# A change to a kernel

A Trainium2 kernel in raw Bass. Each change is traced through the code before it is run; then its result is given, and at the end why.

## The inputs

From the reference program:

~~~python
D_MODEL = 1024
BATCH = 1
SEQ = 512
DEPTH = 2
N_GROUPS = 4
GROUP = D_MODEL // N_GROUPS
CHUNK = 64
HGRN_HEADS = 4
GLA_HEADS = 4
GLA_KEY = GROUP // (2 * GLA_HEADS)
GLA_GATE_RANK = 16
GLA_GATE_NORM = 16.0
RWKV_HEADS = 4
RWKV_HEAD = GROUP // RWKV_HEADS
RWKV_DECAY_RANK = 64
RWKV_A_RANK = 64
RWKV_V_RANK = 32
RWKV_GATE_RANK = 160
RWKV_LNX_EPS = 64e-5
RET_HEADS = 4
RET_KEY = GROUP // RET_HEADS
ROPE_BASE = 10000.0
HGRN_COLS = (GROUP, GROUP, GROUP, GROUP)
GLA_COLS = (GLA_HEADS * GLA_KEY, GLA_HEADS * GLA_KEY, GROUP, GLA_GATE_RANK, GROUP)
RWKV_COLS = (GROUP, GROUP, GROUP, RWKV_DECAY_RANK, RWKV_A_RANK, RWKV_GATE_RANK)
RET_COLS = (GROUP, GROUP, GROUP, GROUP)
MIXER_COLS = (sum(HGRN_COLS), sum(GLA_COLS), sum(RWKV_COLS), sum(RET_COLS))
IN_COLS = sum(MIXER_COLS)
FFN_DENSE = 2816
N_EXPERTS = 8
TOP_K = 2
FFN_EXPERT = 1408
N_DENSE = (DEPTH + 1) // 2
N_MOE = DEPTH // 2
DN_ALPHA = (2.0 * DEPTH) ** 0.25
DN_BETA = (8.0 * DEPTH) ** -0.25
DEPTH_2 = 1
def setup_inputs(seed=0):
    out = dict(first_inputs(seed))
    for name, value in second_inputs(seed + 1).items():
        if name != "x":
            out[name + "_2"] = value
    return out
def setup_inputs(seed=0):
    import zlib
    import numpy as np
    out = dict(_drawn_inputs(seed))
    spreads = {}
    factors = {'hgrn_lb_logits': 2.89,
     'hgrn_norm_g': 21.505,
     'gla_gate_b': 3.937,
     'gla_norm_g': 18.705,
     'rwkv_w2': 3.565,
     'rwkv_a0': 3.14,
     'rwkv_k_k': 8.0,
     'rwkv_k_a': 5.276,
     'rwkv_r_k': 4.347,
     'rwkv_lnx_g': 28.781,
     'rwkv_lnx_b': 8.0,
     'rwkv_v0': 61.192,
     'conv_b_2': 2.984,
     'b_rg_2': 40.306,
     'b_ig_2': 22.272,
     'sinks_2': 4.179,
     'ffn2_post_g_2': 3.734,
     'rwkv_v1': 8.0,
     'rwkv_v2': 8.0}
    for name, (base, spread) in spreads.items():
        noise = np.random.default_rng([zlib.crc32(name.encode()), seed]).standard_normal(out[name].shape)
        drawn = base * np.exp(spread * noise) if base else spread * noise
        out[name] = jnp.asarray(drawn.astype(out[name].dtype))
    for name, factor in factors.items():
        out[name] = (out[name] * factor).astype(out[name].dtype)
    return out
~~~

## The kernel

This version passes the check below. Parts that the changes do not touch are left out, as marked.

~~~python
import numpy as np
import concourse.bass as bass
from concourse import mybir
F32 = mybir.dt.float32
I32 = mybir.dt.int32
U32 = mybir.dt.uint32
ACT = mybir.ActivationFunctionType
ALU = mybir.AluOpType
AX = mybir.AxisListType
P = 128
SEQ = 512
D = 1024
# ... lines 13 to 15 left out
GROUP = 256
NHEAD = 4
HD = 64
# ... lines 19 to 28 left out
HQ, HF, GQ, GK, RR, RK, RV, RWA, RG, RQ, RKK = 0, 2, 4, 5, 6, 8, 10, 12, 13, 15, 17
# ... lines 30 to 32 left out
IN_PIECES = [[(0, 256)], [(256, 256)], [(512, 256)], [(768, 256)], [(1024, 256)], [(1280, 256)], [(1552, 256)],
             [(1808, 256)], [(2064, 256)], [(2320, 256)], [(2576, 256)], [(2832, 32), (1536, 96)], [(2864, 256)], [(3120, 256)], [(3376, 256)], [(3632, 256)]]
IN_UNITS = [two_tiles(HQ), two_tiles(HF), [("T", 0, 0, 256)], [("T", 256, 0, 256)], two_tiles(GQ),
            [("T", 512, 0, 256)], [("T", 768, 0, 256)], two_tiles(RR), two_tiles(RK), two_tiles(RV),
# ... lines 37 to 42 left out
IN2_UNITS = [two_tiles(2 * i) for i in range(7)] + [[("T", 0, 0, 128)]]
OUT_PIECES = [[(256 * i, 256)] for i in range(4)]
OUT_UNITS = [[("T", 256 * i, 0, 256)] for i in range(4)]
QH = 8
PRE1, PRE_MIX, PRE2, G_OUT, CONV_W, CONV_B, B_RG, B_IG, LAM = 0, 8, 16, 24, 32, 48, 52, 56, 60
TOKW = 1536
PAR = {}
# ... lines 50 to 55 stand in the diff
HT0 = TOK0 + TT * TOKW
ARENA = 44672
WSP0 = 2 * DT * SEQ
assert TOK0 + TT * TOKW == SCR and WSP0 + PSPL * 2 * DT * PW <= FT0 - D and HT0 + PRAW * DT * PW <= ARENA
# ... lines 60 to 84 left out
NCF = sum(n for _, n in CF.values())
# ... lines 86 to 93 left out
class Signal:
    def __init__(self, nc, name):
        self.sem, self.base, self.sent = nc.alloc_semaphore(name), 0, 0
    def up(self, n=1, times=1):
        self.sent += n * times
        return self.sem, n
    def at(self, n):
        return self.sem, self.base + n
class Steps:
    def __init__(self, eng, count):
        self.eng, self.count = eng, count
    def __call__(self, ins):
        ins.then_inc(*self.count.up())
    def wait(self):
        self.eng.wait_ge(*self.count.at(self.count.sent))
    def link(self, ins):
        self(ins)
        self.wait()
# ... lines 112 to 117 stand in the diff
            off = self.placed if at is None else at + self.arena_at
            if at is None:
                self.placed += (n + 7) // 8 * 8
            return nc.alloc_sbuf_tensor_at(name, [P, n], dt, offset=base + 4 * off)[:, :]
# ... lines 122 to 124 left out
        self.PAR = place("par_sb", 2 * NPAR + 12)
        self.SM = place("small", P)
# ... lines 127 to 152 left out
    def sig(self, name):
        if name not in self.counts:
            self.counts[name] = Signal(self.nc, name)
        return self.counts[name]
    def close(self):
        for s in self.counts.values():
            s.base, s.sent = s.base + s.sent, 0
    def cf(self, name):
        a, n = CF[name]
        return self.CF[:, a:a + n]
    def par(self, l, name, i=0):
        a = PAR[name][0] + l * NPAR + i
        return self.PAR[:, a:a + 1]
    def bank(self, b, n=HALF):
        return self.PS[:, b * HALF:b * HALF + n]
    def first_units(self, gate, up, kind="ffn", n=2):
# ... lines 169 to 174 left out
    def stage_ffn(self, passes, gate_w, up_w, down_w):
        nc, H, XR, HID, TMP = self.nc, self.H, self.XR, self.HID, self.TMP
        GSPL, DSPL, GRAW, DRAW = self.GSPL, self.DSPL, self.GRAW, self.DRAW
# ... lines 178 to 182 left out
        G, N = passes * FU, passes * 2 * FU
# ... lines 184 to 332 left out
    def ft(self, i, n=1):
        return self.A[:, FT0 + i * SEQ:FT0 + (i + n) * SEQ]
    def tok(self, col, n=GROUP):
        return self.area(TOK0, TT, TOKW)[:, :, col:col + n]
    def stage_load(self, ahead):
        nc, ap = self.nc, self.ap
        loaded = self.sig("inputs_loaded")
        with nc.Block() as block:
            @block.sync
            def _(sp):
                sp.dma_start(self.H, ap["x"][0].rearrange("(t p) d -> p t d", p=P)).then_inc(*loaded.up(16))
                sp.dma_start(self.CF[:, :], ap["const_f"]).then_inc(*loaded.up(16))
                sp.dma_start(self.PAR[:, 0:2 * NPAR], ap["par"]).then_inc(*loaded.up(16))
# ... lines 346 to 350 left out
            def _(act):
                for n in ("gate_up_hi_ready", "down_hi_ready", "silu_done", "hidden_hi_ready", "scatter_matrix_ready", "tokens_hi_ready", "outputs_hi_ready"):
# ... lines 353 to 358 stand in the diff
            def _(pe):
                for n in ("gate_up_products", "down_products", "pick_turned", "gathered", "scattered"):
                    pe.sem_inc(*self.sig("moe_" + n).up(8))
        self.close()
    def stage_to_feature(self, src, dst, scale=None, src_factor=None, split=None, ahead=None):
        nc, PS = self.nc, self.PS
        turned, moved, parts, read = self.sig("turned_to_feature"), self.sig("feature_tile_copied"), self.sig("feature_tile_split"), self.sig("source_scaled")
        ident = self.cf("ident")
        with nc.Block() as block:
            @block.sync
            def _(sp):
                if ahead is not None:
                    ahead(sp)
            @block.tensor
            def _(pe):
                for k in range(DT):
                    for t in range(TT):
                        mm = nc.tensor.transpose(PS[:, k * HALF + t * P:k * HALF + (t + 1) * P], src[:, t, k * P:(k + 1) * P], ident)
                    mm.then_inc(*turned.up())
            @block.scalar
            def _(act):
                for k in range(DT):
                    act.wait_ge(*turned.at(k + 1))
                    if split is not None:
                        nc.scalar.activation(split[:, 0, k, :], self.bank(k), ACT.Copy, scale=1.0 if scale is None else scale(k)).then_inc(*parts.up())
                    elif k % 2 == 0:
                        nc.scalar.activation(dst[:, k, :], self.bank(k), ACT.Copy, scale=1.0 if scale is None else scale(k)).then_inc(*moved.up())
            @block.vector
            def _(dve):
                for k in range(DT):
# ... lines 389 to 392 left out
                    elif k % 2 == 1:
# ... lines 394 to 396 left out
                        else:
                            nc.vector.tensor_scalar(dst[:, k, :], self.bank(k), scale(k), None, ALU.mult).then_inc(*moved.up())
# ... lines 399 to 402 left out
        self.close()
    def load_piece(self, sp, w, pieces, raw_at, p):
        width, at = sum(n for _, n in pieces[p]), 0
        raw = self.area(raw_at, PRAW, DT * PW)[:, p % PRAW, 0:DT * width].rearrange("p (k c) -> p k c", k=DT)
        for c, n in pieces[p]:
            sp.dma_start(raw[:, :, at:at + n], w[:, c:c + n].rearrange("(k p) c -> p k c", p=P)).then_inc(*self.sig(f"w_piece_loaded{p % PRAW}").up(16))
# ... lines 409 to 415 stand in the diff
        copied = [self.sig("projection_copied_act"), self.sig("projection_copied_dve")]
# ... lines 417 to 424 stand in the diff
            def _(sp):
                for p in range(PRAW, len(pieces)):
                    sp.wait_ge(*hi.at(p - PRAW + 1))
                    sp.wait_ge(*lo.at(p - PRAW + 1))
# ... lines 429 to 436 stand in the diff
                    kind, _, c, n = u
                    if j == 0 or flat[j - 1][0] != p:
                        pe.wait_ge(*hi.at(p + 1))
                        pe.wait_ge(*lo.at(p + 1))
                    if j >= 8:
                        pe.wait_ge(*copied[turn(j)].at(nth(j - 8)))
                    ws = [WSPL[p % PSPL][:, s, 0:DT * width[p]].rearrange("p (k c) -> p k c", k=DT)[:, :, c:c + n] for s in range(2)]
                    for part in range(parts):
                        per = DT // parts
                        for k in range(part * per, (part + 1) * per):
                            first, last = k == part * per, k == (part + 1) * per - 1
                            if kind == "F":
# ... lines 449 to 457 left out
                    if j + 1 == len(flat) or flat[j + 1][0] != p:
                        pe.wait_ge(*done.at(j + 1))
                        pe.sem_inc(*used.up())
            @block.scalar
            def _(act):
                j = 0
                for p in range(len(pieces) + 1):
                    if p < len(pieces):
                        act.wait_ge(*loaded[p % PRAW].at(dmas(p)))
                        if p >= PSPL:
# ... lines 468 to 477 stand in the diff
                for p in range(len(pieces) + 1):
                    if p < len(pieces):
                        dve.wait_ge(*hi.at(p + 1))
# ... lines 481 to 498 stand in the diff
        step = self.sig("dve_steps")
        q, f = self.ft(HQ, 2), self.ft(HF, 2)
        lb, om = SM[:, 64:66], SM[:, 66:68]
        a0, a1 = PAR["lb0"][0] + l * NPAR, PAR["lb1"][0] + l * NPAR
# ... lines 503 to 527 left out
    def stage_gla_gates(self, l, g, x):
        nc, ap = self.nc, self.ap
        loaded, mm_done, x_ready, log_done, step = (self.sig(n) for n in (
# ... lines 531 to 533 left out
        astep = self.sig("act_steps")
        with nc.Block() as block:
            @block.sync
            def _(sp):
                sp.dma_start(w2, ap["gla_gate_w2"][l]).then_inc(*loaded.up(16))
            @block.tensor
            def _(pe):
                pe.wait_ge(*loaded.at(16))
                nc.tensor.matmul(self.bank(0), w2, self.ft(LOW)[GLR_ROW:GLR_ROW + 16, :], start=True, stop=True).then_inc(*mm_done.up())
# ... lines 543 to 554 left out
            def _(act):
                s = Steps(act, astep)
                act.wait_ge(*x_ready.at(1))
                s.link(nc.scalar.activation(g, x, ACT.Abs))
                s.link(nc.scalar.activation(g, g, ACT.Exp, scale=-1.0))
                nc.scalar.activation(g, g, ACT.Ln, bias=1.0).then_inc(*log_done.up())
# ... lines 561 to 569 left out
        step, astep, diff, exps, qk, mms, taken, cleared, bare, sums = (self.sig(n) for n in (
            "dve_steps", "act_steps", "decay_difference", "decay_factor", "decayed_qk_ready", "score_products", "scores_taken", "scores_cleared",
            "bare_queries_ready", "decay_sums"))
# ... lines 573 to 652 left out
    def stage_state(self, S, Qc, KD, DEC, V, T, kd, O, KT, Z):
        nc, PS = self.nc, self.PS
        turned, kt_ready, out_mm, z_mm, z_ready, o_ready, step = (self.sig(n) for n in (
            "key_turned", "key_token_major_ready", "chunk_output_products", "state_products", "state_ready", "chunk_output_ready", "dve_steps"))
        hpt = P // kd
        N = hpt * HD
        s_v = S.rearrange("p (n i) -> p n i", i=P)
        with nc.Block() as block:
# ... lines 661 to 683 left out
            def _(dve):
# ... lines 685 to 687 left out
                for c in range(TT - 1):
                    dve.wait_ge(*z_mm.at(c + 1))
                    z = Z[:, c, :].rearrange("p (j n) -> p j n", n=N)
                    own = (self.HSUM if kd == HD else self.GMASK).unsqueeze(1).broadcast_to([P, T, N])
# ... lines 692 to 701 left out
            def _(act):
                for c in range(TT):
                    act.wait_ge(*out_mm.at(c + 1))
                    nc.scalar.activation(O[:, c, :], self.bank(4 + c, GROUP), ACT.Copy).then_inc(*o_ready.up())
        self.close()
    def stage_head_norm(self, O, SQ, gate, out, eps, center=False, gain=None, bias=None, bonus=None, silu_gate=True):
        nc, SM = self.nc, self.SM
        step, var_ready, root_ready, gate_ready = self.sig("dve_steps"), self.sig("head_variance_ready"), self.sig("head_root_ready"), self.sig("head_gate_ready")
        N = TT * NHEAD
# ... lines 711 to 715 left out
        with nc.Block() as block:
# ... lines 717 to 740 left out
            def _(act):
                if silu_gate:
                    nc.scalar.activation(gate, gate, ACT.Silu).then_inc(*gate_ready.up())
                act.wait_ge(*var_ready.at(1))
                nc.scalar.activation(var, var, ACT.Sqrt).then_inc(*root_ready.up())
# ... lines 746 to 768 stand in the diff
                for i, x in enumerate((q, k)):
                    for j in range(2):
                        mm = nc.tensor.matmul(self.bank(2 * i + j), self.SWAP, x[:, j * SEQ:(j + 1) * SEQ], start=True, stop=True)
                mm.then_inc(*swapped.up())
                pe.wait_ge(*rotated.at(1))
                for c in range(TT):
                    for h in range(NHEAD):
# ... lines 776 to 802 stand in the diff
                    s.link(nc.vector.tensor_tensor(t3(x), t3(x), bc(cs), ALU.mult))
                    if i == 0:
                        s.link(nc.vector.tensor_tensor(x, x, tmp, ALU.add))
                s.link(nc.vector.tensor_tensor(k, k, tmp, ALU.add))
                nc.vector.tensor_scalar(k, k, HD ** -0.5, None, ALU.mult).then_inc(*rotated.up())
                dve.wait_ge(*rotated.at(1))
# ... lines 809 to 820 left out
    RW_AT, RW_BT, RW_KT, RW_VT = 4096, 5120, 6144, 7168
    RW_M, RW_MAK, RW_MRB, RW_MRK = 8192, 10240, 12288, 14336
    RW_T, RW_U, RW_X, RW_PT = 16384, 18432, FT0, FT0 + 2048
    RW_SMALL = HT0 + DT * SEQ
    RW_Z = 20480
    RW_C, RW_LR, RW_KK, RW_G, RW_T1, RW_T2 = (TOK0 + 1024 * i for i in range(6))
# ... lines 827 to 837 stand in the diff
        g2a, g2b = self.area(self.RW_T + 256, 256), self.area(self.RW_T + 512, 256)
# ... lines 839 to 847 left out
        with nc.Block() as block:
# ... lines 849 to 856 left out
                    sp.dma_start(v2, ap["rwkv_v2"][l - 1]).then_inc(*loaded.up(16))
# ... lines 858 to 871 stand in the diff
                nc.vector.tensor_tensor(t1, kk, kk, ALU.mult).then_inc(*kk_sq.up())
                s.link(nc.vector.memset(rst, 1.0))
                s.link(nc.vector.memset(chunk(rst)[:, :, 0:1], 0.0))
                dve.wait_ge(*gates.at(4))
# ... lines 876 to 879 left out
                nc.vector.tensor_tensor(t2, c, t2, ALU.subtract).then_inc(*cum_ready.up())
# ... lines 881 to 903 left out
                dve.wait_ge(*exps.at(3))
# ... lines 905 to 909 left out
                for j in range(2):
                    s(nc.vector.scalar_tensor_tensor(two(r)[j], two(r)[j], self.par(l, "r_k", j), two(k)[j], ALU.mult, ALU.mult))
# ... lines 912 to 918 stand in the diff
                act.wait_ge(*mms.at(1))
                for j in range(2):
                    nc.scalar.activation(two(t2)[j], self.bank(j), ACT.Sigmoid, bias=self.par(l, "w0", j)).then_inc(*gates.up())
                for j in range(2):
                    nc.scalar.activation(two(a)[j], self.bank(2 + j), ACT.Sigmoid, bias=self.par(l, "a0", j)).then_inc(*gates.up())
                s(nc.scalar.activation(gt, PS[:, 4 * HALF:6 * HALF], ACT.Copy))
                if l > 0:
                    act.wait_ge(*v_mm.at(2))
                    for j in range(2):
                        nc.scalar.activation(two(At)[j], self.bank(2 + j), ACT.Sigmoid, bias=self.par(l, "v0", j)).then_inc(*v_cp.up())
# ... lines 929 to 936 left out
            def _(pe):
# ... lines 938 to 951 left out
                if l > 0:
                    pe.wait_ge(*gates.at(4))
                    for j in range(2):
                        mm = nc.tensor.matmul(self.bank(0)[0:32, :], v1[:, j, :], two(v)[j], start=j == 0, stop=j == 1)
                    mm.then_inc(*v_mm.up())
                    pe.wait_ge(*v_cp.at(1))
                    for j in range(2):
                        mm = nc.tensor.matmul(self.bank(2 + j), v2[:, j * P:(j + 1) * P], t32, start=True, stop=True)
                    mm.then_inc(*v_mm.up())
        self.close()
# ... lines 962 to 968 stand in the diff
        pairs = [(Bt, Am, self.RW_M, STRICT), (Kt, Am, self.RW_MAK, STRICT), (Bt, Rm, self.RW_MRB, INCL), (Kt, Rm, self.RW_MRK, INCL)]
        turns = [(At, self.RW_AT), (Bt, self.RW_BT), (Kt, self.RW_KT), (v, self.RW_VT)]
        n3 = lambda x: x.rearrange("p (n i) -> p n i", i=P)
        bonus = self.area(self.RW_SMALL + 16, 16)
        with nc.Block() as block:
            @block.gpsimd
            def _(pool):
                for i, o in enumerate((self.RW_M, self.RW_MAK, self.RW_MRB, self.RW_MRK)):
                    nc.gpsimd.memset(self.area(o, 2048), 0.0).then_inc(*cleared.up())
            @block.tensor
            def _(pe):
# ... lines 980 to 987 left out
                def turn(i):
                    for c in range(TT):
                        for j in range(2):
                            o = 2048 + i % 2 * 1024 + c * GROUP + j * P
                            mm = nc.tensor.transpose(PS[:, o:o + P], turns[i][0][:, j * SEQ + c * P:j * SEQ + (c + 1) * P], self.cf("ident"))
                    mm.then_inc(*turned.up())
# ... lines 994 to 1010 left out
            def _(dve):
                for x, src in ((Am, At), (Rm, Rt)):
                    for i in range(2):
                        own, other = slice(i * HD, (i + 1) * HD), slice((1 - i) * HD, (2 - i) * HD)
# ... lines 1015 to 1021 left out
                U = n3(self.area(self.RW_U, 2048))
# ... lines 1023 to 1026 left out
            def _(act):
                for i, (_, o) in enumerate(turns):
                    act.wait_ge(*turned.at(i + 1))
                    nc.scalar.activation(self.area(o, 1024), PS[:, 2048 + i % 2 * 1024:3072 + i % 2 * 1024], ACT.Copy).then_inc(*copied.up())
                act.wait_ge(*turned.at(5))
                nc.scalar.activation(bonus, PS[:, 2048:2064], ACT.Copy).then_inc(*copied.up())
        self.close()
    def stage_rwkv_solve(self):
# ... lines 1035 to 1037 left out
        M, T, U, X = (self.area(o, NHEAD, TT, P) for o in (self.RW_M, self.RW_T, self.RW_U, self.RW_X))
# ... lines 1039 to 1064 left out
            def _(act):
                for l in range(1, LEVELS):
                    for h in range(NHEAD):
                        act.wait_ge(*x_mm.at((l - 1) * NHEAD + h + 1))
                        nc.scalar.activation(X[:, h, :, :], b3(h), ACT.Copy).then_inc(*x_ready.up())
# ... lines 1070 to 1083 left out
    def stage_rwkv_scan(self):
        nc, PS = self.nc, self.PS
        pre_mm, y_ready, p_ready, u0_mm, u0_ready, sa_mm, sa_ready, z_mm, z_ready, o_mm, o_ready, step = (self.sig(n) for n in (
            "rwkv_precomputed", "rwkv_y_ready", "rwkv_p_ready", "rwkv_u0_products", "rwkv_u0_ready", "rwkv_sa_products", "rwkv_sa_ready",
            "state_products", "state_ready", "chunk_output_products", "chunk_output_ready", "dve_steps"))
        U = self.area(self.RW_U, NHEAD, TT, P)
# ... lines 1090 to 1095 left out
        rows = lambda h: slice((h % 2) * HD, (h % 2) * HD + HD)
# ... lines 1097 to 1164 left out
            def _(act):
                act.wait_ge(*pre_mm.at(1))
                nc.scalar.activation(PT, PS[:, 1024:2048], ACT.Copy).then_inc(*p_ready.up())
                for c in range(TT):
                    act.wait_ge(*o_mm.at(c + 1))
                    nc.scalar.activation(O[:, c, :], self.bank(c, GROUP), ACT.Copy).then_inc(*o_ready.up())
# ... lines 1171 to 1175 left out
        self.stage_stream(w, OUT_PIECES, OUT_UNITS, FT0, copy_out, engines=1)
# ... lines 1177 to 1180 left out
        loaded, var_ready, root_ready, step, normed = (self.sig(n) for n in ("gain_rows_loaded", "variance_ready", "root_ready", "dve_steps", "rows_normed"))
        with nc.Block() as block:
            @block.sync
            def _(sp):
                sp.dma_start(G, row_g.partition_broadcast(P)).then_inc(*loaded.up(16))
                sp.dma_start(Bb, row_b.partition_broadcast(P)).then_inc(*loaded.up(16))
# ... lines 1187 to 1205 left out
            def _(act):
                act.wait_ge(*var_ready.at(1))
                nc.scalar.activation(rs, rs, ACT.Sqrt).then_inc(*root_ready.up())
        self.close()
    def stage_router(self, router):
        nc, SM = self.nc, self.SM
# ... lines 1212 to 1214 left out
        gates = SM[:, 0:32].rearrange("p (t e) -> p t e", e=8)
        loaded, mms, centred, exped, step = (self.sig(n) for n in ("router_loaded", "router_products", "router_centred", "router_exped", "dve_steps"))
# ... lines 1217 to 1219 left out
            def _(sp):
                sp.dma_start(rw, router.rearrange("(k p) e -> p k e", p=P)).then_inc(*loaded.up(16))
            @block.tensor
            def _(pe):
                pe.wait_ge(*loaded.at(16))
                for t in range(TT):
                    for k in range(DT):
                        mm = nc.tensor.matmul(self.PS[:, t * 8:(t + 1) * 8], self.HT[:, k, t * P:(t + 1) * P], rw[:, k, :], start=k == 0, stop=k == DT - 1)
                mm.then_inc(*mms.up())
# ... lines 1229 to 1255 left out
            def _(act):
                act.wait_ge(*centred.at(1))
                nc.scalar.activation(pr, lg, ACT.Exp).then_inc(*exped.up())
        self.close()
    def block_one(self):
# ... lines 1261 to 1267 left out
        row = lambda i: self.area(FT0 - 1024 + i * GROUP, GROUP)
        pieces_in = lambda l: self.first_pieces(ap["w_in"][l], IN_PIECES, HT0)
        self.stage_load(pieces_in(0))
# ... lines 1271 to 1277 stand in the diff
            self.stage_head_norm(O, SQ, self.tok(256), ygrp(0), RMS_EPS, gain=row(0))
            self.stage_gla_gates(l, g1, x1)
            self.stage_decay_scores(self.ft(GQ), self.ft(GK), g1, 1, 32, S, Qc[:, 0:SEQ], KD[:, 0:SEQ], DEC[:, 0:4], 0)
            self.stage_state(S, Qc, KD, DEC, self.tok(512), 1, 32, O, KT[:, 0:SEQ].rearrange("p (c n) -> p c n", n=P), Z)
            self.stage_head_norm(O, SQ, self.tok(768), ygrp(1), RMS_EPS, gain=row(1))
            self.stage_retention_scores(S, Qc, KD, DEC, 0)
            self.stage_state(S, Qc, KD, DEC, self.tok(1024), 2, HD, O, KT.rearrange("p (c n) -> p c n", n=GROUP), Z)
# ... lines 1285 to 1307 left out
            self.stage_layer_norm(rows[l * 5 + 2], rows[l * 5 + 3])
            if l == 0:
                self.stage_to_feature(self.H, None, split=self.XR, ahead=pieces_in(1))
    def stage_slots(self, ahead):
        nc, H, HR, SM = self.nc, self.H, self.HR, self.SM
        sel, selc, tri, ones = self.area(SLOT_TMP, TT, 8), self.area(SLOT_TMP + 32, TT, 8), self.area(SLOT_TMP + 64, P), self.area(SLOT_TMP + 192, P)
# ... lines 1314 to 1320 stand in the diff
            def _(sp):
                sp.dma_start(self.IOTA, self.ap["slot_iota"].partition_broadcast(P)).then_inc(*iota_in.up(16))
                ahead(sp)
                sp.wait_ge(*iota_in.at(16))
            @block.scalar
            def _(act):
                nc.scalar.activation(HR[:, 0], H, ACT.Copy).then_inc(*rounded.up())
# ... lines 1328 to 1352 left out
            def _(pe):
                pe.wait_ge(*ready.at(1))
                flat = lambda x: x.rearrange("p t e -> p (t e)")
                nc.tensor.matmul(self.bank(0, 32), tri, flat(sel), start=True, stop=False)
                nc.tensor.matmul(self.bank(0, 32), ones, flat(selc), start=False, stop=True)
                nc.tensor.matmul(self.bank(1, 8), ones, tot, start=True, stop=True).then_inc(*mms.up())
        self.close()
    def stage_moe(self, gate_w, up_w, down_w):
        nc, H, HR, HID, TMP, XE, PSEL, PT, YE = self.nc, self.H, self.HR, self.HIDS, self.TMP, self.XE, self.PSEL, self.PT, self.YE
        GSPL, DSPL, GRAW, DRAW, SM = self.GSPL, self.DSPL, self.GRAW, self.DRAW, self.SM
        N, E, DU = CAP, N_EXPERTS, 2 * FU
        gates = SM[:, 0:32].rearrange("p (t e) -> p t e", e=8)
# ... lines 1365 to 1376 left out
        def before(f, L):
# ... lines 1378 to 1625 left out
        loaded, copied = self.sig("inputs_loaded"), self.sig("residual_added")
        with nc.Block() as block:
            @block.sync
            def _(sp):
                sp.dma_start(self.PAR[:, 0:64], ap["par2"]).then_inc(*loaded.up(16))
                sp.wait_ge(*loaded.at(16))
            @block.vector
            def _(dve):
                nc.vector.tensor_copy(self.X2, self.H).then_inc(*copied.up())
        self.close()
    def root_mean_square(self, dve, s, x, junk, ss, n, eps, var_ready, root_ready, factor=1.0):
# ... lines 1637 to 1644 left out
    def norm_factor(self, dve, s, ss, sums, var_ready, root_ready, nth, factor=1.0):
# ... lines 1646 to 1658 left out
        step, sums, var_ready, root_ready, factor_ready, normed = (self.sig(n) for n in (
            "dve_steps", "squares_summed", "variance_ready", "root_ready", "norm_factor_ready", "rows_normed"))
# ... lines 1661 to 1671 left out
            def _(dve):
                s = Steps(dve, step)
                self.norm_factor(dve, s, ss, sums, var_ready, root_ready, 1)
                dve.sem_inc(*factor_ready.up())
                for t in (0, 2):
                    s(nc.vector.tensor_scalar(H[:, t, :], X2[:, t, :], ss[:, t:t + 1], None, ALU.mult))
        self.close()
    def stage_post_norm(self, row, factor, last=False):
        nc, H, X2, out = self.nc, self.H, self.X2, self.ap["out"]
        ss, ss2, G, junk = self.SM[:, 64:68], self.SM[:, 68:72], self.area(0, D), self.area(4096, TT, D)
        step, sums, var_ready, root_ready, factor_ready, added, scaled, normed, loaded, stored = (self.sig(n) for n in (
# ... lines 1683 to 1686 left out
            def _(sp):
                sp.dma_start(G, row.partition_broadcast(P)).then_inc(*loaded.up(16))
                if last:
                    for t in range(TT):
                        sp.wait_ge(*added.at(t + 1))
                        sp.dma_start(out[0, t * P:(t + 1) * P, :], X2[:, t, :]).then_inc(*stored.up(16))
                    sp.wait_ge(*stored.at(16 * TT))
# ... lines 1694 to 1726 left out
        self.close()
    def stage_lru(self, YT, rl):
        nc, ap, PS = self.nc, self.ap, self.PS
        x, gate = (self.ft(i, 4).rearrange("p (j t) -> p j t", t=SEQ) for i in (L2X, L2G))
        xc, r, ig, th, u, h = (self.area(o, 4, SEQ) for o in (0, 2048, 4096, 6144, 8192, 12288))
        Wr, Wi = self.area(10240, 4, P), self.area(10752, 4, P)
# ... lines 1733 to 1739 stand in the diff
            def _(pool):
                for w in (Wr, Wi):
                    nc.gpsimd.memset(w, 0.0).then_inc(*zeroed.up())
            @block.sync
            def _(sp):
                sp.wait_ge(*zeroed.at(2))
                for w, name in ((Wr, "w_rg_2"), (Wi, "w_ig_2")):
                    src = ap[name][0].rearrange("(j b) i o -> b i j o", b=2)
                    for b in range(2):
                        a = slice(b * HD, (b + 1) * HD)
                        sp.dma_start(w[a, :, a], src[b]).then_inc(*loaded.up(16))
# ... lines 1751 to 1826 left out
    def stage_attention(self, YT, ra):
        nc, ap, PS = self.nc, self.ap, self.PS
        q, k = self.ft(L2Q, 4), self.ft(L2K, 2)
# ... lines 1830 to 1833 left out
        MA, snk = self.area(18432, 256), self.area(18688, QH)
        mx, dn = ([self.area(o + HG * i, HG) for i in range(2)] for o in (18696, 18704))
# ... lines 1836 to 1842 stand in the diff
        turned_at = 3 * 1024
        with nc.Block() as block:
            @block.sync
            def _(sp):
                sp.dma_start(MA, ap["window"]).then_inc(*loaded.up(16))
                sp.dma_start(snk, ap["rows"][13, 0:QH].partition_broadcast(P)).then_inc(*loaded.up(16))
# ... lines 1849 to 1941 left out
    def out_two(self, w, rl, ra):
        nc = self.nc
        def copy_out(engine, u, t, b):
            y, n = self.H[:, t, u[1]:u[1] + u[3]], u[3]
            step = self.sig("dve_steps")
            nc.vector.tensor_scalar(y, self.bank(b, n), rl[:, t:t + 1], None, ALU.mult).then_inc(*step.up())
            nc.vector.wait_ge(*step.at(step.sent))
            return nc.vector.scalar_tensor_tensor(y, self.bank(b)[:, n:2 * n], ra[:, t:t + 1], y, ALU.mult, ALU.add)
# ... lines 1950 to 1956 stand in the diff
                ahead(sp)
            @block.scalar
            def _(act):
                for k in range(DT):
                    nc.scalar.activation(XR[:, 0, k, :], x[:, k, :], ACT.Copy).then_inc(*rounded.up())
            @block.vector
            def _(dve):
                for k in range(DT):
                    dve.wait_ge(*rounded.at(k + 1))
                    nc.vector.tensor_tensor(XR[:, 1, k, :], x[:, k, :], XR[:, 0, k, :].bitcast(F32), ALU.subtract).then_inc(*rest.up())
        self.close()
    def block_two(self):
# ... lines 1969 to 1971 left out
        rows = ap["rows"]
# ... lines 1973 to 1983 left out
        self.stage_to_feature(H, None, scale=col(PRE_MIX), split=self.XR, ahead=self.first_pieces(ap["w_in_2"][0], IN2_PIECES, HT0))
# ... lines 1985 to 1991 left out
def shape_constants():
    ar = np.arange(P)
    j, i = ar[:, None], ar[None, :]
    cf = np.zeros((P, NCF), np.float32)
# ... lines 1996 to 2036 left out
    par = []
# ... lines 2038 to 2042 left out
    rows = []
# ... lines 2044 to 2075 left out
~~~

## The check

Each version is built for the chip and then run in the instruction-level simulator with its race detector on. The run must end, and the outputs must be finite and agree with the reference within bounds. A version can fail by a data race, a semaphore race, a deadlock, NaN or inf, wrong values, a read of memory that it has not written, or a refusal by the build. The simulator fills memory that was never written with NaN and refuses most reads of bytes that still belong to an earlier tile.

## Change 1, to the kernel above

~~~diff
--- before.py
+++ after.py
@@ -50,6 +50,8 @@
 for _name, _n in (("lb0", 2), ("lb1", 2), ("gate_b", 1), ("mu", 9), ("w0", 2), ("a0", 2), ("k_k", 2), ("k_a", 2), ("r_k", 2), ("v0", 2)):
     PAR[_name] = (sum(n for _, n in PAR.values()), _n)
 NPAR = sum(n for _, n in PAR.values())
+OWN_MU = 96
+ROT0 = 20480
 SCR = 38912
 FT0 = 23040
 TOK0 = FT0 + NFT * SEQ
@@ -112,6 +114,7 @@
 class Kernel:
     def __init__(self, nc, ap):
         self.nc, self.ap, self.counts = nc, ap, {}
+        self.rotary = nc.dram_tensor("rotary", (2, P, SEQ), F32, kind="Internal").ap()
         base = (nc.sbuf_base + 31) // 32 * 32
         self.placed = 0
         def place(name, n, at=None, dt=F32):
@@ -353,6 +356,10 @@
                     act.sem_inc(*self.sig("moe_" + n).up(8))
             @block.vector
             def _(dve):
+                dve.wait_ge(*loaded.at(80))
+                for l in range(2):
+                    a = PAR["mu"][0] + l * NPAR
+                    nc.vector.tensor_scalar(self.SM[:, OWN_MU + 9 * l:OWN_MU + 9 * l + 9], self.PAR[:, a:a + 9], -1.0, 1.0, ALU.mult, ALU.add).then_inc(*self.sig("dve_steps").up())
                 for n in ("gate_up_lo_ready", "down_lo_ready", "hidden_product_done", "hidden_lo_ready", "sum_done", "pick_ready", "part_sums_ready", "tokens_lo_ready", "outputs_lo_ready"):
                     dve.sem_inc(*self.sig("moe_" + n).up(8))
             @block.tensor
@@ -409,7 +416,7 @@
             at += n
     def first_pieces(self, w, pieces, raw_at):
         return lambda sp: [self.load_piece(sp, w, pieces, raw_at, p) for p in range(PRAW)]
-    def stage_stream(self, w, pieces, units, raw_at, copy_out, parts=1, engines=2, row=None):
+    def stage_stream(self, w, pieces, units, raw_at, copy_out, parts=1, engines=2, row=None, shift=None, beside=None):
         nc, XR, WSPL = self.nc, self.XR, self.WSPL
         loaded = [self.sig(f"w_piece_loaded{r}") for r in range(PRAW)]
         hi, lo, used, done, row_loaded = (self.sig(n) for n in ("w_piece_hi_ready", "w_piece_lo_ready", "w_piece_used", "projection_products", "gain_rows_loaded"))
@@ -417,8 +424,11 @@
         raw = self.area(raw_at, PRAW, DT * PW)
         width = [sum(n for _, n in p) for p in pieces]
         flat = [(p, u, t) for p, us in enumerate(units) for u in us for t in (range(TT) if u[0] == "T" else [0])]
-        turn = lambda j: j % 2 if engines == 2 else 1
-        nth = lambda j: j // 2 + 1 if engines == 2 else j + 1
+        shifted = [shift is not None and shift(u) is not None for _, u, _ in flat]
+        turns = [1 if engines == 1 or shifted[j] else j % 2 for j in range(len(flat))]
+        turn = lambda j: turns[j]
+        nth = lambda j: turns[:j + 1].count(turns[j])
+        scaled = self.sig("projection_own_part_ready")
         dmas = lambda p: 16 * sum(len(x) for x in pieces[p % PRAW + PRAW:p + 1:PRAW])
         with nc.Block() as block:
             @block.sync
@@ -429,8 +439,12 @@
                     self.load_piece(sp, w, pieces, raw_at, p)
                     if p == PRAW and row is not None:
                         sp.dma_start(self.area(FT0 - D, D), row.partition_broadcast(P)).then_inc(*row_loaded.up(16))
+                    if beside is not None:
+                        beside(sp, p)
                 if row is not None:
                     sp.wait_ge(*row_loaded.at(16))
+                if beside is not None:
+                    beside(sp, None)
             @block.tensor
             def _(pe):
                 for j, (p, u, t) in enumerate(flat):
@@ -468,10 +482,16 @@
                             act.wait_ge(*used.at(p - PSPL + 1))
                         nc.scalar.activation(WSPL[p % PSPL][:, 0, 0:DT * width[p]], raw[:, p % PRAW, 0:DT * width[p]], ACT.Copy).then_inc(*hi.up())
                     while j < len(flat) and flat[j][0] < p:
-                        if turn(j) == 0:
+                        if shifted[j]:
+                            act.wait_ge(*done.at(j + 1))
+                            out, _, own = shift(flat[j][1])
+                            nc.scalar.activation(out, self.bank(j % 8), ACT.Copy, scale=own).then_inc(*scaled.up())
+                        elif turn(j) == 0:
                             act.wait_ge(*done.at(j + 1))
                             copy_out(0, flat[j][1], flat[j][2], j % 8).then_inc(*copied[0].up())
                         j += 1
+                    if beside is not None:
+                        beside(act, p)
             @block.vector
             def _(dve):
                 j = 0
@@ -481,18 +501,72 @@
                         nc.vector.tensor_tensor(WSPL[p % PSPL][:, 1, 0:DT * width[p]], raw[:, p % PRAW, 0:DT * width[p]],
                                                 WSPL[p % PSPL][:, 0, 0:DT * width[p]].bitcast(F32), ALU.subtract).then_inc(*lo.up())
                     while j < len(flat) and flat[j][0] < p:
-                        if turn(j) == 1:
+                        if shifted[j]:
+                            dve.wait_ge(*scaled.at(sum(shifted[:j + 1])))
+                            out, before, _ = shift(flat[j][1])
+                            nc.vector.scalar_tensor_tensor(out[:, 1:SEQ], self.bank(j % 8)[:, 0:SEQ - 1], before, out[:, 1:SEQ], ALU.mult, ALU.add).then_inc(*copied[1].up())
+                        elif turn(j) == 1:
                             dve.wait_ge(*done.at(j + 1))
                             copy_out(1, flat[j][1], flat[j][2], j % 8).then_inc(*copied[1].up())
                         j += 1
-        self.close()
-    def project(self, w, pieces, units, row, ft, tok):
+                    if beside is not None:
+                        beside(dve, p)
+        self.close()
+    def project(self, w, pieces, units, row, ft, tok, l=None, beside=None):
         nc = self.nc
         def copy_out(engine, u, t, b):
             kind, where, _, n = u
             out, src = (tok(where, n)[:, t, :], self.bank(b, n)) if kind == "T" else (ft(where)[0:n, :], self.bank(b)[0:n, :])
             return nc.vector.tensor_copy(out, src) if engine else nc.scalar.activation(out, src, ACT.Copy)
-        self.stage_stream(w, pieces, units, HT0, copy_out, row=row)
+        def shift(u):
+            i = u[1] - RR
+            if l is None or u[0] == "T" or not 0 <= i < 9:
+                return None
+            return ft(u[1]), self.par(l, "mu", i), self.SM[:, OWN_MU + 9 * l + i:OWN_MU + 9 * l + i + 1]
+        self.stage_stream(w, pieces, units, HT0, copy_out, row=row, shift=shift, beside=beside)
+    def rotary_beside(self):
+        nc, ap = self.nc, self.ap
+        ang, n1, x = (self.area(ROT0 + SEQ * i, SEQ) for i in range(3))
+        pos = n1.bitcast(I32)
+        loaded, step, angles, trig, stored = (self.sig(n) for n in ("positions_loaded", "dve_steps", "angles_ready", "sines_ready", "rotary_stored"))
+        MAGIC = 12582912.0
+        C1, C2 = 6.28125, 0.0019350051879882812
+        C3 = float(2.0 * np.pi - C1 - C2)
+        LIM = 3.1415925
+        def turn(dve, turn):
+            s = Steps(dve, step)
+            s.link(nc.vector.tensor_scalar(n1, ang, 1.0 / (2.0 * np.pi), turn, ALU.mult, ALU.add))
+            s.link(nc.vector.tensor_scalar(n1, n1, MAGIC, None, ALU.add))
+            s.link(nc.vector.tensor_scalar(n1, n1, MAGIC, None, ALU.subtract))
+            s.link(nc.vector.scalar_tensor_tensor(x, n1, -C1, ang, ALU.mult, ALU.add))
+            s.link(nc.vector.scalar_tensor_tensor(x, n1, -C2, x, ALU.mult, ALU.add))
+            s.link(nc.vector.scalar_tensor_tensor(x, n1, -C3, x, ALU.mult, ALU.add))
+            s.link(nc.vector.tensor_scalar(x, x, turn * 2.0 * np.pi, None, ALU.add))
+            nc.vector.tensor_scalar(x, x, LIM, -LIM, ALU.min, ALU.max).then_inc(*angles.up())
+        def beside(eng, p):
+            if eng is nc.sync:
+                if p == 2:
+                    nc.sync.dma_start(pos, ap["positions"][0].partition_broadcast(P)).then_inc(*loaded.up(16))
+                if p in (8, 13):
+                    i = p // 13
+                    nc.sync.wait_ge(*trig.at(i + 1))
+                    nc.sync.dma_start(self.rotary[i], x).then_inc(*stored.up(16))
+                if p is None:
+                    nc.sync.wait_ge(*stored.at(32))
+            elif eng is nc.scalar:
+                if p in (5, 11):
+                    nc.scalar.wait_ge(*angles.at(p // 11 + 1))
+                    nc.scalar.activation(x, x, ACT.Sin).then_inc(*trig.up())
+            elif p == 3:
+                s = Steps(nc.vector, step)
+                nc.vector.wait_ge(*loaded.at(16))
+                s.link(nc.vector.tensor_copy(ang, pos))
+                s.link(nc.vector.tensor_scalar(ang, ang, self.cf("invf"), None, ALU.mult))
+                turn(nc.vector, 0.0)
+            elif p == 9:
+                nc.vector.wait_ge(*stored.at(16))
+                turn(nc.vector, 0.25)
+        return beside
     def stage_hgrn_gates(self, l, k):
         nc, SM = self.nc, self.SM
         sig_done, f_done, lb_ready, act_done = self.sig("hgrn_sigmoid_done"), self.sig("hgrn_f_done"), self.sig("hgrn_lb_step"), self.sig("hgrn_log_done")
@@ -746,23 +820,19 @@
         self.close()
     def stage_retention_scores(self, S, Qc, KD, DEC, base):
         nc, ap, PS = self.nc, self.ap, self.PS
-        loaded, step, asteps, swapped, rotated, mms, angles, trig = (self.sig(n) for n in (
-            "retention_tables_loaded", "dve_steps", "act_steps", "rotary_swapped", "rotary_ready", "score_products", "angles_ready", "sines_ready"))
+        loaded, step, swapped, rotated, mms = (self.sig(n) for n in (
+            "retention_tables_loaded", "dve_steps", "rotary_swapped", "rotary_ready", "score_products"))
         q, k = self.ft(RQ, 2), self.ft(RKK, 2)
-        pos = self.area(base, SEQ).bitcast(I32)
-        ang, n1, sn, cs = (self.area(base + SEQ * i, SEQ) for i in (1, 2, 3, 4))
+        sn, cs = self.area(base + SEQ * 3, SEQ), self.area(base + SEQ * 4, SEQ)
         tab = self.area(base + SEQ * 5, NRET)
         tmp = self.area(base + SEQ * 5 + 1088, 2 * SEQ)
-        MAGIC = 12582912.0
-        C1, C2 = 6.28125, 0.0019350051879882812
-        C3 = float(2.0 * np.pi - C1 - C2)
-        LIM = 3.1415925
         t3 = lambda x: x.rearrange("p (a t) -> p a t", t=SEQ)
         bc = lambda x: x.unsqueeze(1).broadcast_to([P, 2, SEQ])
         with nc.Block() as block:
             @block.sync
             def _(sp):
-                sp.dma_start(pos, ap["positions"][0].partition_broadcast(P)).then_inc(*loaded.up(16))
+                sp.dma_start(sn, self.rotary[0]).then_inc(*loaded.up(16))
+                sp.dma_start(cs, self.rotary[1]).then_inc(*loaded.up(16))
                 sp.dma_start(tab, ap["ret_c"]).then_inc(*loaded.up(16))
             @block.tensor
             def _(pe):
@@ -776,27 +846,10 @@
                         r, col = (h % 2) * HD, (h // 2) * SEQ + c * P
                         mm = nc.tensor.matmul(self.bank(4 + h)[:, c * P:(c + 1) * P], k[r:r + HD, col:col + P], q[r:r + HD, col:col + P], start=True, stop=True)
                 mm.then_inc(*mms.up())
-            @block.scalar
-            def _(act):
-                for i, x in enumerate((sn, cs)):
-                    act.wait_ge(*angles.at(i + 1))
-                    nc.scalar.activation(x, x, ACT.Sin).then_inc(*trig.up())
             @block.vector
             def _(dve):
                 s = Steps(dve, step)
-                dve.wait_ge(*loaded.at(32))
-                s.link(nc.vector.tensor_copy(ang, pos))
-                s.link(nc.vector.tensor_scalar(ang, ang, self.cf("invf"), None, ALU.mult))
-                for i, (x, turn) in enumerate(((sn, 0.0), (cs, 0.25))):
-                    s.link(nc.vector.tensor_scalar(n1, ang, 1.0 / (2.0 * np.pi), turn, ALU.mult, ALU.add))
-                    s.link(nc.vector.tensor_scalar(n1, n1, MAGIC, None, ALU.add))
-                    s.link(nc.vector.tensor_scalar(n1, n1, MAGIC, None, ALU.subtract))
-                    s.link(nc.vector.scalar_tensor_tensor(x, n1, -C1, ang, ALU.mult, ALU.add))
-                    s.link(nc.vector.scalar_tensor_tensor(x, n1, -C2, x, ALU.mult, ALU.add))
-                    s.link(nc.vector.scalar_tensor_tensor(x, n1, -C3, x, ALU.mult, ALU.add))
-                    s.link(nc.vector.tensor_scalar(x, x, turn * 2.0 * np.pi, None, ALU.add))
-                    nc.vector.tensor_scalar(x, x, LIM, -LIM, ALU.min, ALU.max).then_inc(*angles.up())
-                dve.wait_ge(*trig.at(2))
+                dve.wait_ge(*loaded.at(48))
                 dve.wait_ge(*swapped.at(1))
                 for i, x in enumerate((q, k)):
                     s.link(nc.vector.tensor_tensor(t3(tmp), t3(PS[:, 2 * i * HALF:(2 * i + 2) * HALF]), bc(sn), ALU.mult))
@@ -827,11 +880,9 @@
     RW_O, RW_U0 = FT0 + 15 * SEQ, FT0 + 17 * SEQ
     def stage_rwkv_gates(self, l):
         nc, ap, PS = self.nc, self.ap, self.PS
-        loaded, step, astep, shifted, lowrank, mms, gates, v_mm, v_cp, kk_sq, kk_sum, kk_root, root, cum_ready, exps = (self.sig(n) for n in (
-            "rwkv_weights_loaded", "dve_steps", "act_steps", "rwkv_shifted", "rwkv_low_rank_ready", "rwkv_gate_products", "rwkv_gates_ready",
+        loaded, step, astep, lowrank, mms, gates, v_mm, v_cp, kk_sq, kk_sum, kk_root, root, cum_ready, exps = (self.sig(n) for n in (
+            "rwkv_weights_loaded", "dve_steps", "act_steps", "rwkv_low_rank_ready", "rwkv_gate_products", "rwkv_gates_ready",
             "rwkv_value_products", "rwkv_value_step", "rwkv_kk_squares", "rwkv_kk_sums", "rwkv_kk_clamped", "rwkv_kk_norm", "decay_sums", "rwkv_decay_factors"))
-        X = self.ft(RR, 9).rearrange("p (n t) -> p n t", t=SEQ)
-        Dd = self.area(8192, 9, SEQ)
         r, k, v = self.ft(RR, 2), self.ft(RK, 2), self.ft(RV, 2)
         wa, g0, g1 = self.ft(RWA), self.ft(RG), self.ft(LOW)[0:32, :]
         w2a2 = self.area(self.RW_T, 256)
@@ -858,14 +909,6 @@
             @block.vector
             def _(dve):
                 s = Steps(dve, step)
-                s(nc.vector.tensor_tensor(Dd[:, 0:8, 1:SEQ], X[:, 0:8, 0:SEQ - 1], X[:, 0:8, 1:SEQ], ALU.subtract))
-                s(nc.vector.tensor_tensor(Dd[0:32, 8, 1:SEQ], X[0:32, 8, 0:SEQ - 1], X[0:32, 8, 1:SEQ], ALU.subtract))
-                s(nc.vector.tensor_scalar(Dd[:, 0:8, 0:1], X[:, 0:8, 0:1], -1.0, None, ALU.mult))
-                s.link(nc.vector.tensor_scalar(Dd[0:32, 8, 0:1], X[0:32, 8, 0:1], -1.0, None, ALU.mult))
-                for j in range(9):
-                    n = 32 if j == 8 else P
-                    nc.vector.scalar_tensor_tensor(X[0:n, j, :], Dd[0:n, j, :], self.par(l, "mu", j)[0:n, :], X[0:n, j, :], ALU.mult, ALU.add).then_inc(*shifted.up())
-                dve.wait_ge(*shifted.at(9))
                 for j in range(2):
                     s(nc.vector.tensor_scalar(two(kk)[j], two(k)[j], self.par(l, "k_k", j), None, ALU.mult))
                 s.wait()
@@ -912,7 +955,6 @@
             @block.scalar
             def _(act):
                 s = Steps(act, astep)
-                act.wait_ge(*shifted.at(9))
                 nc.scalar.activation(wa[0:64, :], wa[0:64, :], ACT.Tanh).then_inc(*lowrank.up())
                 nc.scalar.activation(g0, g0, ACT.Sigmoid).then_inc(*lowrank.up())
                 nc.scalar.activation(g1, g1, ACT.Sigmoid).then_inc(*lowrank.up())
@@ -962,7 +1004,7 @@
     def stage_rwkv_scores(self, l):
         nc, PS = self.nc, self.PS
         heads_ready, mms, taken, turned, copied, step, cleared = (self.sig(n) for n in (
-            "rwkv_heads_apart", "score_products", "scores_taken", "rwkv_turned", "rwkv_token_major_ready", "dve_steps", "scores_cleared"))
+            "rwkv_heads_apart", "score_products", "scores_taken", "turned_to_feature", "rwkv_token_major_ready", "dve_steps", "scores_cleared"))
         At, Bt, Rt, Kt = (self.area(o, 1024) for o in (self.RW_A, self.RW_B, self.RW_R, self.RW_K))
         v, r = self.ft(RV, 2), self.ft(RR, 2)
         Am, Rm = self.area(self.RW_T1, 2, 1024), self.area(self.RW_C, 2, 1024)
@@ -1271,7 +1313,7 @@
         self.stage_to_feature(self.H, None, split=self.XR)
         for l in range(2):
             rows = ap["rows"]
-            self.project(ap["w_in"][l], IN_PIECES, IN_UNITS, rows[l * 5 + 4], self.ft, self.tok)
+            self.project(ap["w_in"][l], IN_PIECES, IN_UNITS, rows[l * 5 + 4], self.ft, self.tok, l=l, beside=self.rotary_beside() if l == 0 else None)
             self.stage_hgrn_gates(l, kf)
             self.stage_decay_scores(self.ft(HQ, 2), kf, self.ft(HF, 2), 2, HD, S, Qc, KD, DEC, 0)
             self.stage_state(S, Qc, KD, DEC, self.tok(0), 2, HD, O, KT.rearrange("p (c n) -> p c n", n=GROUP), Z)
@@ -1314,7 +1356,7 @@
         tot, mx, nb = self.area(SLOT_TMP + 320, 8), self.area(SLOT_TMP + 328, 1), self.area(SLOT_TMP + 329, 1)
         gates = SM[:, 0:32].rearrange("p (t e) -> p t e", e=8)
         SVW = self.SVW
-        step, rounded, ready, mms, iota_in = (self.sig(n) for n in ("dve_steps", "tokens_rounded", "slot_inputs_ready", "slot_products", "slot_iota_loaded"))
+        step, rounded, ready, mms, iota_in = (self.sig(n) for n in ("dve_steps", "feature_tile_split", "slot_inputs_ready", "slot_products", "slot_iota_loaded"))
         FAR = -4096.0
         with nc.Block() as block:
             @block.sync
@@ -1733,7 +1775,7 @@
         ls, l1, ones = self.area(11264, 4), self.area(11268, 4), self.area(11272, 1)
         zeroed, loaded, step, astep, conv_ready, mms, gates, lam_ready, logits, th_ready, var_ready, root_ready, gelu_ready, sq_ready, sum_mm = (self.sig(n) for n in (
             "lru_weights_zeroed", "mixer_tables_loaded", "dve_steps", "act_steps", "lru_conv_ready", "lru_gate_products", "lru_gates_ready",
-            "lru_lambda_ready", "lru_log_a_ready", "lru_tanh_ready", "lru_square_ready", "root_ready", "lru_gelu_ready", "lru_squares_ready", "lru_square_sums"))
+            "lru_lambda_ready", "lru_log_a_ready", "lru_tanh_ready", "variance_ready", "root_ready", "lru_gelu_ready", "lru_squares_ready", "lru_square_sums"))
         col = lambda base, j: self.PAR[:, base + j:base + j + 1]
         with nc.Block() as block:
             @block.gpsimd
@@ -1836,7 +1878,7 @@
         O, SQ = self.area(18944, TT, 512), self.area(12288, TT, 512)
         loaded, step, mms, p_in, p_out, turned, pt_ready, o_mm, o_ready, var_ready, root_ready, y_mm, y_ready = (self.sig(n) for n in (
             "mixer_tables_loaded", "dve_steps", "score_products", "softmax_centred", "softmax_exped", "probabilities_turned", "probabilities_ready",
-            "chunk_output_products", "chunk_output_ready", "variance_ready", "root_ready", "attention_turned", "attention_feature_ready"))
+            "chunk_output_products", "chunk_output_ready", "variance_ready", "root_ready", "turned_to_feature", "feature_tile_copied"))
         slot = lambda h: 2 * (h % 2) + h // 2
         w0 = lambda u: P if u < 2 else 0
         sc = lambda u: PS[:, 1024 * (u % 3):1024 * (u % 3) + 1024]
@@ -1950,7 +1992,7 @@
         self.stage_stream(w, OUT_PIECES, OUT_UNITS, FT0, copy_out, parts=2, engines=1)
     def stage_split(self, x, ahead):
         nc, XR = self.nc, self.XR
-        rounded, rest = self.sig("x_rounded"), self.sig("x_rest_ready")
+        rounded, rest = self.sig("feature_tile_split"), self.sig("feature_tile_copied")
         with nc.Block() as block:
             @block.sync
             def _(sp):
~~~

### Trace

1. Hunks in order.
- Constants: OWN_MU = 96 (columns of SM) and ROT0 = 20480 (arena).
- `__init__`: a DRAM tensor `rotary` of 2 x 128 x 512 floats.
- `stage_load`, DVE: a wait for 80 and two writes of 1 - mu to SM[96:114].
- `stage_stream`: new `shift` and `beside`; `turns` replaces the parity rule, `nth` is redefined, `scaled` is new; the sync, ACT and DVE loops change.
- `project` gets `shift`; `rotary_beside` is new, working on arena 20480 to 22016.
- Retention scores: the sine work becomes two loads.
- RWKV gates: the shift block and its waits go.
- `rwkv_turned`, `tokens_rounded`, `lru_square_ready`, the attention names and the `stage_split` names are replaced by names of other stages.
- `block_one`: passes `l`, and `beside` for layer 0.

2. `stage_load`. The DVE waits for loaded 80, which is five DMAs of 16. Three are printed; the others fall in left-out lines. The writes go to SM[96:105] and SM[105:114], inside P = 128 columns. par_sb is read after the loads. The HGRN gates use SM[64:68], and no printed line before the projection writes 96 to 113.

3. Arena for the rotary work. HT0 = TOK0 + 4*1536 = SCR = 38912. The assert HT0 + PRAW*2048 <= 44672 (PW 256 by the piece widths) allows PRAW = 2 at most. WSP0 = 8192, and PSPL*4096 must fit below FT0 - D = 22016, so PSPL is at most 3 and the split ends at 20480 or lower. `ang`, `n1` and `x` occupy 20480 to 22016, and the gain rows start at 22016. They touch without overlap.

4. The order of the `beside` work, taking PRAW = 2. SP issues positions at p = 2. DVE waits for them at p = 3 and raises angles to 1. ACT runs Sin after p = 5's copies. SP at p = 8 waits for trig 1 and stores. DVE at p = 9 waits stored 16 before rewriting `x`. ACT at p = 11 waits angles 2. SP at p = 13 waits trig 2 and stores, and ends on stored 32. Each wait looks back to an earlier piece, so this chain alone has no cycle. A later layer's load from DRAM follows the completed 32.

5. The arithmetic of the shift. ACT writes out = (1 - mu)*bank, raising `scaled`. DVE waits for that count, then adds mu*bank[:, 0:511] to out[:, 1:512]. Column 0 keeps (1 - mu)*x, the same as x + mu*(0 - x). Both engines read one bank but in sequence, by `scaled`. For tile LOW (i = 8) all 128 rows are scaled, including the GLA rows; that needs mu to be 0 below row 31, and the packing of `par` is left out. This stays open.

6. The PE's bank reuse. The unchanged line is `pe.wait_ge(*copied[turn(j)].at(nth(j - 8)))`. The old code had turn(j) = turn(j - 8), since 8 is even. Does that still hold? Flat indices, with four entries per T unit: p0 has 0-1, p1 has 2-3, p2 has 4-7, p3 has 8-11, p4 has 12-13, p5 has 14-17, p6 has 18-21, p7 (RR) has 22-23, p8 (RK) has 24-25, p9 (RV) has 26-27. From the column widths p10 (RWA, RG) has 28-29, p11 (LOW) has 30, p12 (RQ) has 31-32, p13 has 33-34, and the T pieces follow to 42. The unit lines for p10 on are left out, but `shift` takes tiles 6 to 14, nine of them.
So `turns` is j % 2 for 0..21, 1 for 22..30, and j % 2 again from 31. The engine and the count now come from two different entries.

7. First trips: j = 8 gives turn 0 and nth(0) = 1, correct. j = 21 gives turn 1 and nth(13) = 7, correct. j = 22 gives turn 1, while turn(14) = 0 and nth(14) = 8: the PE waits for the DVE's eighth copy (j = 15), not for ACT's copy of j = 14 out of bank 6. Is bank 6 rewritten while being read? The piece start also waits hi.at(8). ACT issues that split at p = 7, after copying j = 14 in its iteration p = 6 (`flat[j][0] < p`), and the Trainium skill's PSUM page calls ScalarE's queue strict FIFO. So this wrong wait is probably masked; 24, 26 and 28 look the same. No stall here either: the DVE reaches 8 at j = 15.

8. j = 30: turn 1, nth(22) = 11 + 1 = 12, met by the DVE's entry 22. j = 31: turn 1, nth(23) = 13, met. j = 32: turn 0, while turn(24) = 1 and nth(24) counts ones in 0..24, which is 11 odd entries to 21 plus 22, 23, 24, so 14. The PE waits for copied[0] >= 14.
What can copied[0] hold by then? Only ACT's `elif turn(j) == 0` branch raises it; shifted entries raise `scaled` instead. Even entries 0..20 give 11. The next raise is for j = 32 itself, making 12, and that follows `act.wait_ge(*done.at(33))`, which needs the matmul of j = 32. Count 14 needs j = 36. The PE stands before its own matmul for ever.

9. Does this rest on the left-out units? If the odd entry before RQ moved by one, the first even unshifted entry would be 31 or 32's neighbour, and its j - 8 would still be a shifted entry with a DVE count above 11. ACT's count would still be 11. The base of a Signal does not help: `close()` resets `sent`, and `at` adds the same base.

10. Follow-on of the stall: ACT at p = 13 copies entries of piece 12 and waits done 33, DVE cannot pass hi 14 and later, and SP waits on hi or on the final stores. Nothing outside the block raises copied[0].

11. Remaining places. Retention: three loads make 48, matching `loaded.at(48)`, and `cs`, `sn` are written by them. RWKV gates: ACT's and DVE's waits on `shifted` go with their producer, and the data was finished in the projection stage. The renamed semaphores each count from the base set at `close()`; the names printed within each changed stage do not collide.

12. Weighing. The unproved padding of mu and the mismatched wait from j = 22 on are only possible faults. The stall at j = 32 of the first projection holds on every schedule, because ACT's counter stops at 11 against a demand for 14. The expected end is a hang in layer 0's `project`.

Verdict before the run: it deadlocks (chance of passing: 3 in 100).

### Result

The version deadlocked.

~~~text
DeadlockException: Deadlock detected!
simulate(): machine quiescent with 48 timeline(s) still parked — deadlock:
  core 0 I-1111: parked on SemWait { wait: SyncWait { sync_type: semaphore, id: 138, ant_name: Some("projection_copied_act"), wait_mode: sem_ge_imm, wait_value: Some(14), wait_reg: None }, receive_overhead_ns: 29 }
  core 0 I-1128: par
~~~

## Trying a fix

Step 8 found it: the printed record's `projection_copied_act`, wait_value 14, is the PE's wait at j = 32, pairing `turn(32)` = 0 with `nth(24)` = 14. The message is cut after that record. Indexing both by `j - 8` also mends step 7's wrong waits.

~~~diff
--- before.py
+++ after.py
@@ -454,5 +454,5 @@
                         pe.wait_ge(*lo.at(p + 1))
                     if j >= 8:
-                        pe.wait_ge(*copied[turn(j)].at(nth(j - 8)))
+                        pe.wait_ge(*copied[turn(j - 8)].at(nth(j - 8)))
                     ws = [WSPL[p % PSPL][:, s, 0:DT * width[p]].rearrange("p (k c) -> p k c", k=DT)[:, :, c:c + n] for s in range(2)]
                     for part in range(parts):
~~~

Each wait now names the engine that frees the bank. Entry 32 asks the DVE for 14, which shifted entry 24 supplies; entry 22 asks ACT for 8, which entry 14 supplies. No new count or space arises. Left-out lines may still hide a fault behind the stall: mu not zero below row 31 of LOW, or columns 96 to 113 of SM overwritten before layer 1. Both seem less likely than a pass. Chance of passing: 84 in 100.

The patched version passed the check.

The pass confirms that pairing `turn(j - 8)` with `nth(j - 8)` removes the stall and that no other fault behind it fails the check; the patched version was not run on a chip. It is a cure and gives up no part of the change. The pass does not show that the old waits at 22, 24, 26 and 28 did harm. The forecast's doubts about `mu` and SM rested on left-out lines.

## Why change 1 failed

The deciding rule comes from the code: a count is meaningful only on the semaphore whose increments it counts. Before the change entries j and j - 8 always had the same engine, by equal parity or by `engines=1`, so taking the semaphore from one and the count from the other did no harm. By that arithmetic a chip would hang too; not run.

The trace in hindsight. The forecast of the trace was right, and step 8 decided it.

Step 9, "would be 31 or 32's neighbour": 31 is odd; with the layout moved by one, the first even unshifted entry is 30 or 32.

Step 10, "DVE cannot pass hi 14": ACT issues piece 13's split before waiting on done 33, so with PSPL 2 or 3 the DVE passes 14 and stops at 15. "SP waits on hi or on the final stores": with PRAW 2 its last hi wait is 14 and both stores can finish.

Entries from p10 and the PRAW and PSPL values rested on left-out lines. Step 7's mispaired waits are gone in the patched version. Step 5's padding doubt is settled for the simulator only, since that version keeps the shift.

To carry over. When a change replaces a fixed alternation of engines by a table, check that each bank-reuse wait takes both the semaphore and the count from the entry that last used the bank, and run it at the first entries after the irregular stretch begins and after it ends.
